# A change to a kernel

A Trainium2 kernel in raw Bass. Each change is traced through the code before it is run; then its result is given, and at the end why.

## The inputs

From the reference program:

~~~python
D_MODEL = 1024
BATCH = 1
SEQ = 512
DEPTH = 1
GRID_W = 64
CTX_LEN = 256
SSD_EXPAND = 2
D_INNER = SSD_EXPAND * D_MODEL
SSD_HEADDIM = 64
SSD_HEADS = D_INNER // SSD_HEADDIM
SSD_GROUPS = 4
SSD_STATE = 128
SSD_CONV = 5
SSD_CHUNK = 128
D_BC = SSD_GROUPS * SSD_STATE
D_XBC = D_INNER + 2 * D_BC
POOL_WINDOWS = (2, 4, 8, 16)
POOL_WIDTH = D_MODEL
POOL_GROUPS = len(POOL_WINDOWS)
POOL_GROUP_DIM = POOL_WIDTH // POOL_GROUPS
IN_SPLITS = (D_INNER, D_INNER + D_XBC, D_INNER + D_XBC + 2 * SSD_HEADS,
             D_INNER + D_XBC + 2 * SSD_HEADS + POOL_WIDTH)
IN_COLS = IN_SPLITS[-1] + 2 * D_MODEL
MOE_GROUPS = 4
MOE_EXPERTS_PER_GROUP = 8
MOE_EXPERTS = MOE_GROUPS * MOE_EXPERTS_PER_GROUP
MOE_TOP_K = 2
D_EXPERT = 512
MOE_BLOCK = 256
DEEPNORM_ALPHA = (2.0 * DEPTH) ** 0.25
DEEPNORM_BETA = (8.0 * DEPTH) ** -0.25
NORM_EPS = 1e-5
HEAD_DIM = 64
ATTN_HEADS = 8
ATTN_WIDTH = ATTN_HEADS * HEAD_DIM
ROPE_DIM = HEAD_DIM // 4
ROPE_THETA = 500000.0
HG_HEADS = 4
def setup_inputs(seed=0):
    out = dict(first_inputs(seed))
    for name, value in second_inputs(seed + 1).items():
        if name != "x":
            out[name + "_2"] = value
    return out
def setup_inputs(seed=0):
    import zlib
    import numpy as np
    out = dict(_drawn_inputs(seed))
    spreads = {}
    factors = {'ctx': 3.192,
     'conv_b': 4.468,
     'd_skip': 3.529,
     'b_router_group': 4.961,
     'b_router_expert': 6.749,
     'ffn1_norm_2': 5.463,
     'mix_norm_2': 3.493,
     'q_norm_2': 8.0,
     'k_norm_2': 8.0,
     'hg_out_norm_2': 7.486,
     'ffn2_norm_2': 7.761}
    for name, (base, spread) in spreads.items():
        noise = np.random.default_rng([zlib.crc32(name.encode()), seed]).standard_normal(out[name].shape)
        drawn = base * np.exp(spread * noise) if base else spread * noise
        out[name] = __import__('jax').numpy.asarray(drawn.astype(out[name].dtype))
    for name, factor in factors.items():
        out[name] = (out[name] * factor).astype(out[name].dtype)
    return out
~~~

## The kernel

This version passes the check below. Parts that the changes do not touch are left out, as marked.

~~~python
from contextlib import ExitStack
import numpy as np
import concourse.bass as bass
from concourse import mybir
F32 = mybir.dt.float32
FR = mybir.dt.float32r
I32 = mybir.dt.int32
U32 = mybir.dt.uint32
ALU = mybir.AluOpType
ACT = mybir.ActivationFunctionType
AX = mybir.AxisListType
ALPHA = 2.0 ** 0.25
# ... lines 13 to 20 left out
NHL = 5
# ... lines 22 to 38 left out
NPC = _n
PR_DTB, PR_ALOG, PR_SKIP, PR_RB = 0, 64, 128, 160
NPR = 196
# ... lines 42 to 64 left out
NKM = _n
# ... lines 66 to 93 left out
        self.of = {}
# ... lines 95 to 98 left out
        self.of[key] = i
# ... lines 100 to 120 left out
class Plan:
    def __init__(self, events):
        self.keys = [(key, kind) for what, key, kind in events if what == "take"]
        self.slot, self.before, self.half, self.half_before = [], [], [], []
        self.taken, self.done, self.lends, self.backs = {}, {}, [], []
        self.index = {key: n for n, (key, _kind) in enumerate(self.keys)}
        self.raw_free, self.half_free = [(i, None) for i in range(NRAW)], [(i, None) for i in range(NHL)]
# ... lines 128 to 184 left out
class ExpertTiles:
    def __init__(self, nc, small, source, slots, at, halves, loads, hi_made, lo_made, pe_out, kept=False):
        self.nc, self.small, self.source, self.slots, self.halves = nc, small, source, slots, halves
        self.loads, self.w_hi, self.w_lo, self.pe_out = loads, hi_made, lo_made, pe_out
        self.at, self.before, had = at, [], {}
# ... lines 190 to 238 left out
    def part(self, h):
        n, p = self.part_of[h]
        i = h % NHL
        return self.halves[:, i, 0, :], self.halves[:, i, 1, :], self.raw(n)[:, 1024 * p:1024 * p + 1024], n
    def hi(self, act, end):
        while self.hi_made < end:
# ... lines 245 to 247 left out
            if h >= NHL:
                act.wait_ge(*self.pe_out.when(("part", h - NHL)))
# ... lines 250 to 270 left out
        self.place, self.before, self.opened, self.numbers = {}, {}, {}, {}
# ... lines 272 to 311 left out
    def __init__(self, pe_out, dve_out, act_out, gathered, scattered, kept=None):
        self.kept = kept
        self.pe_out, self.dve_out, self.act_out = pe_out, dve_out, act_out
# ... lines 315 to 321 left out
        self.nc, self.I, self.source, self.slots, self.halves = nc, I, source, slots, halves
        self.loads, self.w_hi, self.w_lo, self.pe_out = loads, w_hi, w_lo, pe_out
# ... lines 324 to 405 left out
            if self.plan.keys[n][1] == "quad":
                self.quads.ready(act, *self.plan.keys[n][0])
            else:
                act.wait_ge(*self.loads[self.plan.slot[n]].when(n))
            if self.plan.half_before[n] is not None:
                act.wait_ge(*self.pe_out.when(("used", self.plan.half_before[n])))
            self.nc.scalar.activation(hi, raw, ACT.Copy).then_inc(*self.w_hi.next(n))
    def lo(self, dve, *key, taken=False, itself=False):
        while self.lo_made < (self.upto(key) if itself else self.end(key, taken)):
            n = self.lo_made
            self.lo_made += 1
            if self.plan.keys[n][1] not in ("split", "quad"):
                continue
            hi, lo, raw = self.views(n)
            dve.wait_ge(*self.w_hi.when(n))
            self.nc.vector.tensor_tensor(lo, raw, hi.bitcast(F32), ALU.subtract).then_inc(*self.w_lo.next(n))
def build(nc, I, outT, counted):
    first = counted is None
    counted = counted or {}
    made = {}
    ctx = ExitStack()
    with ctx:
        def sem(name):
            return ctx.enter_context(nc.semaphore(name))
        def signal(name, step=1):
            made[name] = Signal(sem(name), counted.get(name, {}), step)
            return made[name]
        psum = Banks([ctx.enter_context(nc.psum_tensor(f"bank{i}", [128, 512], F32)) for i in range(8)],
                     counted.get("banks", {}))
        pe, dve, act, pool, sp = (Engine(e) for e in (nc.tensor, nc.vector, nc.scalar, nc.gpsimd, nc.sync))
        pe_out, dve_out, act_out, pool_out = (signal(n) for n in ("pe_out", "dve_out", "act_out", "pool_out"))
        w_hi, w_lo = signal("w_hi"), signal("w_lo")
        w_load = [signal(f"w_load{i}", 16) for i in range(NRAW)]
        w_early = [signal(f"w_early{i}", 16) for i in range(NMORE)]
        x_load = [signal(f"x_load{i}", 16) for i in range(8 + NPAIR)]
        x_hi, x_lo = signal("x_hi"), signal("x_lo")
        params_in, consts_in, x_again, ctx_in = (signal(n, 16) for n in ("params_in", "consts_in", "x_again", "ctx_in"))
        sel_in = signal("sel_in", 16)
        swap_in = [signal(f"swap_in{i}", 16) for i in range(2)]
        q_load = [signal(f"q_load{i}", 16) for i in range(6)]
        q_sum = [signal(f"q_sum{i}", 16) for i in range(6)]
        x_in = [signal(f"x_in{i}", 16) for i in range(2)]
        spilled = [signal(f"spilled{i}", 16) for i in range(2)]
        z_in = [signal(f"z_in{i}", 16) for i in range(2)]
        yz_out = [signal(f"yz_out{i}", 16) for i in range(2)]
        fetched = [signal(f"fetched{i}", 16) for i in range(4)]
        h2_out, tables_in, scattered, result_out = (signal(n, 16) for n in ("h2_out", "tables_in", "scattered", "result_out"))
        counts_in = signal("counts_in", 16)
        yz_in = [signal(f"yz_in{i}", 16) for i in range(6)]
        gathered = [signal(f"gathered{i}", 16) for i in range(2)]
        y_in = [signal(f"y_in{i}", 16) for i in range(4)]
        arena = ctx.enter_context(nc.sbuf_tensor("arena", [128, WORDS], F32))
        base = nc.sbuf_base - 4 * WORDS
        at = [0]
        def place(name, shape, dt=F32, off=None):
            w = 1
            for x in shape[1:]:
                w *= x
            o_ = at[0] if off is None else off
            w = (w + 7) // 8 * 8
            if off is None:
                at[0] += w
            assert o_ + w <= WORDS, (name, o_ + w)
            return nc.alloc_sbuf_tensor_at(name, shape, dt, offset=base + 4 * o_)
        cur = [0]
        def here(name, shape, dt=F32):
            w = 1
            for x in shape[1:]:
                w *= x
            t_ = place(name, shape, dt, off=cur[0])
            cur[0] += (w + 7) // 8 * 8
            return t_
        def phase(start):
            cur[0] = start
        ZD = nc.dram_tensor("z_scratch", (16, 128, 512), F32, kind="Internal").ap()
        GD = nc.dram_tensor("g_scratch", (16, 128, 512), F32, kind="Internal").ap()
        UD = nc.dram_tensor("u_scratch", (4, 128, 4, 256), F32, kind="Internal").ap()
        YZD = nc.dram_tensor("yz_scratch", (16, 128, 512), F32, kind="Internal").ap()
        H2 = nc.dram_tensor("h2_scratch", (512, 1024), F32, kind="Internal").ap()
        YD = nc.dram_tensor("y_scratch", (1024, 1024), F32, kind="Internal").ap()
# ... lines 486 to 498 stand in the diff
        gi = place("gi", [128, 4, 8], U32)
        vi = place("vi", [128, 4, 8], U32)
        eidi = place("eidi", [128, NOV + 1], I32)
        ix = place("ix", [128, 2, NBLK], U32)
        ixs = place("ixs", [128, 2, NBLK], U32)
        WROW, WROWS = (place("WROW" + p, [128, NBLK]) for p in ("", "S"))
        eids = place("eids", [128, 32], I32)
        SQ = place("SQ", [128, 512])
        RA = place("RA", [128, 512])
        TMP_AT = at[0]
        TMP = [place(f"tmp{i}", [128, 512]) for i in range(6)]
        DEC = at[0]
        dec = place("dec", [128, 6, 64])
        acs2 = place("acs2", [128, 4, 2, 64])
        acs = acs2[:, :, 0, :]
        src = place("src", [128, 4, 64])
        eacs = place("eacs", [128, 4, 64])
        tw = place("tw", [128, 4, 64])
        etot = place("etot", [128, 4, 64])
        cw = place("cw", [128, 2, 64])
        ats = place("ats", [128, 512], FR)
        oneh = place("oneh", [128, 64, 1], FR)
        DEC_END = at[0]
        W0 = at[0]
        XT = place("XT", [128, 8, 512])
        W1 = at[0]
        phase(W1)
# ... lines 526 to 535 stand in the diff
        Y = here("Y", [128, 4, 512])
        SQ3 = here("SQ3", [128, 512])
        XS = here("XS", [128, 4, 512])
        BT = here("BT", [128, 512])
        CTt = here("CTt", [128, 512])
        Bt = here("Bt", [128, 4, 128])
        CBT = here("CBT", [128, 512])
        XC = here("XC", [128, 2, 512])
        Bc = here("Bc", [128, 2, 128])
        ST = [here(f"ST{d}", [128, 512]) for d in range(2)]
        XCW = here("XCW", [128, 2, 512])
        CA.append(here("CA2", [128, 776]))
        dg = here("dg", [128, 8])
        coef = here("coef", [128, 4, 8])
        FB = [here(f"FB{i}", [128, 512]) for i in range(2)]
        SC = here("SC", [128, 8, 32])
        assert cur[0] <= W0 + 4096 + 8192
        E4 = [[TMP[0], TMP[1]], [TMP[2], TMP[3]]]
        SE = [TMP[2], TMP[3]]
        DG = TMP[2]
        MROW = XCW[:, 0, :]
        TQ = [TMP[4], TMP[5]]
# ... lines 558 to 564 stand in the diff
        UU = [[here(f"U{i}{p}", [128, 4, 256], FR) for p in "hl"] for i in range(2)]
        phase(AT)
        YPh = here("YPh", [128, 8, 512], FR)
        YPl = here("YPl", [128, 8, 512], FR)
        DD = [[here(f"D{i}{p}", [128, 2, 512], FR) for p in "hl"] for i in range(2)]
        EARLY_YZ, SPARE = 6, 3
        phase(AT + 8192)
        YZB = [here(f"YZB{i}", [128, 512]) for i in range(EARLY_YZ)]
        phase(AT + 8192)
        YHs = here("YHs", [128, SPARE, 512], FR)
        YLs = here("YLs", [128, SPARE, 512], FR)
        phase(AT + 8192)
        MGs = here("MGs", [128, 4, 2, 512], FR)
# ... lines 578 to 593 stand in the diff
        pairs.append(here("pair3", [128, 2048]))
        assert cur[0] <= AT + 8192
        phase(AT + 8192)
        pairs = [here(f"pair{i}", [128, 2048]) for i in range(2)] + pairs
        XGs = place("XGs", [128, 4, 128], off=W1)[:, :, :]
        GTs_last = XG[0][:, 0:256].rearrange("p (k n) -> p k n", k=2)
        GTs = place("GTs", [128, 2, 128], off=EARLY_YI + 512)[:, :, :]
        ht_pairs = [place(f"ht_pair{i}", [128, 2048], off=HT_AT + 2048 * i) for i in range(4)]
        tmp_pair = place("tmp_pair", [128, 2048], off=TMP_AT + 1024)
# ... lines 603 to 610 stand in the diff
        TTl = here("TTl", [128, 3, 4, 256], FR)
        quad_slots = [here(f"quad{i}", [128, 1024])[:, :] for i in range(4)]
        quad_slots += [place(f"quad{i}", [128, 1024], off=DEC + 1024 * (i - 4))[:, :] for i in (4, 5)]
        BS = place("BS", [128, 8, 512], off=W1 + 2048)
        phase(W1)
# ... lines 616 to 622 stand in the diff
        AL = here("AL", [128, 1280])
        CS = here("CS", [128, 2, 512])
        PT = [here(f"PT{i}", [128, 4, 128]) for i in range(2)]
        MS = [here(f"ms{i}", [128, 8]) for i in range(3)]
        PB = [TMP[0], TMP[1], here("PB2", [128, 512])]
        AL_AT = [0, 128, 384, 768]
        SWAPPED = [TMP[5], PB[2]]
        phase(DEC)
        GG, EX, ATT, HGB = (here("hg" + n_, [128, 512])[:, :] for n_ in "abcd")
        RN = here("RN", [128, 512])
        assert cur[0] <= DEC_END
        phase(DEC)
        RC = here("RC", [128, 4, 512])
        assert cur[0] <= DEC_END
        phase(DEC)
        PICK = here("PICK", [128, 512], FR)
        YOh, YOl = (here("YO" + p, [128, 8, 128], FR) for p in "hl")
        assert cur[0] <= DEC_END
        phase(DEC)
        IDR = here("IDR", [128, 384], FR)
        SHIFT = [IDR[:, 128:384], IDR[:, 0:256]]
        ZZ = here("ZZ", [128, 8, 64])
        RR = here("RR", [128, 1024])
        MU_STD = here("MU_STD", [128, 512])
        assert cur[0] <= DEC_END
        QS = [EX, GG]
        QD, KD, KW, FF = TMP[2][:, :], TMP[3][:, :], TMP[4][:, :], TMP[5][:, :]
        KWT = RA[:, :].rearrange("p (t n) -> p t n", t=4)
        REC = SQ[:, :]
        SS = [CS[:, i // 4, (i % 4) * 128:(i % 4 + 1) * 128] for i in range(8)]
        phase(AT2)
        MXh = here("MXh", [128, 8, 512], FR)
        MXl = here("MXl", [128, 8, 512], FR)
        ro = [0]
        def rc(*shape):
            w = 1
            for x in shape:
                w *= x
            v = rt[:, ro[0]:ro[0] + w]
            ro[0] += w
            assert ro[0] <= 5500
            if len(shape) == 2:
                return v.rearrange("p (a b) -> p a b", a=shape[0])
            if len(shape) == 3:
                return v.rearrange("p (a b c) -> p a b c", a=shape[0], b=shape[1])
            return v
        lg, g8, gm, m32, lm, vm = rc(4, 36), rc(4, 8), rc(4, 8), rc(4, 32), rc(4, 32), rc(4, 8)
        OH, ohs, ga, ex, wt = rc(4, 2, 32), rc(4, 32), rc(4, 1), rc(4, 2), rc(4, 8)
        cnt, ove, send, sst, t32, eid, rk = rc(32), rc(32), rc(32), rc(32), rc(32), rc(NOV + 1), rc(4, 32)
        X, Y_, Q, R1, BL = rc(4, 2), rc(4, 2), rc(4, 2), rc(4, 2), rc(4, 2)
        PRD = rc(4, 2, 32)
        earlier = rc(5, 32)
        LE = rc(NOV, 32)
        SBA = rc(8, 128)
        SBB = rc(8, 2, NBLK)
        fl = rc(2, NBLK)
        em = rc(2, NBLK)
        SBW = rc(8, NBLK)
        GWB = rc(128)[0:36, :]
        bgv, slv, pbi, hi15, bgs, dia, tsl, esl = (rc(32) for _i in range(8))
        hn, scol, SL = rc(1), rc(1), rc(4, 2)
        RANK = rc(128)
        ixf = rc(2, NBLK)
        ROW0 = rc(4, 128)
        aa = TMP[5][:, 0:384].rearrange("p (t h) -> p t h", t=6)
        dtr, ab, e_, u_, l_ = (TMP[i][:, 0:384] for i in range(5))
        hgb = sm[:, 0:16].rearrange("p (k j) -> p k j", j=2)
        hg_, hb_ = hgb[:, :, 0], hgb[:, :, 1]
        ag_, ab_ = sm[:, 16:24], sm[:, 24:32]
        gw = sm[0:64, 72:74]
        lw = sm[:, 16:40]
        dc = sm[:, 40:48]
        gn_, bn_ = sm[:, 48:56], sm[:, 56:64]
        rtok = sm[:, 64:72]
        tok31 = sm[:, 74:75]
        mm, transpose = nc.tensor.matmul, nc.tensor.transpose
        activation = nc.scalar.activation
        tensor_tensor, tensor_scalar = nc.vector.tensor_tensor, nc.vector.tensor_scalar
        scalar_tensor_tensor = nc.vector.scalar_tensor_tensor
        def K(name, w=128, p=128):
            return km[0:p, KM[name]:KM[name] + w]
        def C(name, i, w=1):
            return pc[:, PC[name] + i:PC[name] + i + w]
# ... lines 706 to 714 left out
        ring = Weights(nc, I, lambda k: resolve(I, k),
                       [raw[:, i, :] for i in range(NRAW)] + [early[:, i, :] for i in range(NMORE)], HLB,
# ... lines 717 to 729 left out
        def keep_busy(bank, n):
            for _i in range(n):
                ins = mm(bank[:, :], K("ident"), km[:, 0:512], start=True, stop=True)
# ... lines 733 to 768 left out
        def pe_start():
# ... lines 770 to 782 left out
            pe.wait_ge(*consts_in.when("pr"))
# ... lines 784 to 868 left out
        def pe_scan(gap):
# ... lines 870 to 880 left out
            pe.wait_ge(*consts_in.when("pr"))
            pe.wait_ge(*act_out.when("dtc"))
            for i in range(6):
                ins = transpose(bank[:, i * 64:(i + 1) * 64], CA[0][0:64, cols(i)], K("ident", 64, 64))
# ... lines 885 to 909 left out
            def place_chunk(kind, xc):
                ca = CA[PLACE[xc]]
# ... lines 912 to 916 left out
            for g in range(4):
# ... lines 918 to 957 left out
                for step in range(4):
                    cs_ = (step, 3 - step)
                    for d in range(2):
                        bank = psum.take(pe, ("off", g, step, d))
# ... lines 962 to 965 left out
                        mm(bank[:, :], CTt[:, cols(cs_[d])], ST[d][:, :], start=True, stop=True).then_inc(
                            *pe_out.next(("off", g, step, d)))
# ... lines 968 to 978 left out
                    for d in range(2):
                        psum.give(("off", g, step, d), dve_out, ("tq", g, step, d))
# ... lines 981 to 1210 left out
        def first_ranks(p):
            return km[:, KM["ident"] + 64 * (p % 2):KM["ident"] + 64 * (p % 2) + 32]
# ... lines 1213 to 1227 left out
        def pe_experts(tiles, psum, S, blocks):
# ... lines 1229 to 1255 left out
            def small_gate_up(j):
                pe.wait_ge(*S.act_out.when(("xg", j, 0)))
                bank = psum.take(pe, ("gu", j))
                for a in range(2):
                    n0, gate = tiles.whole(pe, j, "eg", a, 4)
                    n1, up = tiles.whole(pe, j, "eu", a, 4)
                    for kk in range(4):
                        k = 4 * a + kk
                        x = XGs[:, k % 4, 64 * (k // 4):64 * (k // 4) + 64]
# ... lines 1265 to 1752 left out
        def act_start():
            s = KM["sel"]
            nc.scalar.dma_start(km[:, s:NKM], I["km"][:, s:NKM]).then_inc(*sel_in.next("sel"))
            act.wait_ge(*params_in.when("pc"))
# ... lines 1757 to 1770 left out
            nc.scalar.dma_start(km[:, 0:s], I["km"][:, 0:s]).then_inc(*consts_in.next("km"))
            nc.scalar.dma_start(pr[:, :], I["pr"]).then_inc(*consts_in.next("pr"))
# ... lines 1773 to 1784 left out
        def act_scan(gap):
            ring.hi(act, "wdt", 0)
            act.wait_ge(*pe_out.when("dt"))
            activation(CA[0][0:64, 0:512], psum["dt"][0:64, :], ACT.Copy).then_inc(*act_out.next("dt"))
            act.wait_ge(*pe_out.when("dtc"))
            activation(CA[0][0:64, 512:768], psum["dtc"][0:64, 0:256], ACT.Copy).then_inc(*act_out.next("dtc"))
# ... lines 1791 to 1800 left out
            activation(sm[:, 0:64], pr[:, PR_ALOG:PR_ALOG + 64], ACT.Exp).then_inc(*act_out.next("alog"))
# ... lines 1802 to 1811 left out
            act.wait_ge(*consts_in.when("pr"))
            activation(ats[:, :], psum["ats"][:, :], ACT.Copy).then_inc(*act_out.next("ats"))
            for i in range(2):
                p = slice(64 * i, 64 * i + 64)
                activation(oneh[p, :, 0], km[p, KM["ident"] + 64 * i:KM["ident"] + 64 * i + 64], ACT.Copy).then_inc(
# ... lines 1817 to 1831 left out
            for g in range(4):
                made = []
                for kind, xc in ORDER[g]:
# ... lines 1835 to 1840 left out
                    activation(CB[i][:, 2:514], psum[("conv", xc)][:, :], ACT.Copy).then_inc(*act_out.next(("in", xc)))
                    n = 512
                    if kind != "c":
                        n = 770
                        act.wait_ge(*pe_out.when(("convc", xc)))
                        activation(CB[i][:, 516:772], psum[("convc", xc)][:, 0:256], ACT.Copy).then_inc(
# ... lines 1847 to 1850 left out
                    ca = CA[PLACE[xc]][:, 0:n]
# ... lines 1852 to 2024 left out
        def act_experts(tiles, psum, S, blocks):
            def turn_in(j):
                if j:
                    act.wait_ge(*S.pe_out.when(("eu", j - 1, 3)))
                if tiles.small[j]:
                    act.wait_ge(*S.pe_out.when(("xg", j, 0)))
                    activation(XGs, psum[("xg", j, 0)][:, :].rearrange("p (k n) -> p k n", k=4), ACT.Copy).then_inc(
                        *S.act_out.next(("xg", j, 0)))
                    return
                for q in range(2):
                    if S.kept and j == 0 and q == 1:
                        tiles.hi(act, NHL)
# ... lines 2037 to 2381 left out
        def dve_modulation(blocks):
            dve.wait_ge(*pe_out.when(("turned", blocks[-1])))
            for b in blocks:
                tensor_tensor(mod[:, 4 * b:4 * b + 4, :],
                              psum[("turned", blocks[0])][:, 8 * b:8 * b + 8].rearrange("p (c j) -> p c j", j=2),
                              bc(pc[:, PC["b_ada"] + 4 * b:PC["b_ada"] + 4 * b + 4], 2), ALU.add).then_inc(
# ... lines 2388 to 2393 left out
        def dve_modulation_later():
            for b in range(4, 12):
                for a in range(4):
                    yield
                    if a == 3:
                        dve.wait_ge(*pe_out.when(("turned", b)))
                        tensor_tensor(mod[:, 4 * b:4 * b + 4, :],
                                      psum[("turned", b)][:, 0:8].rearrange("p (c j) -> p c j", j=2),
                                      bc(pc[:, PC["b_ada"] + 4 * b:PC["b_ada"] + 4 * b + 4], 2), ALU.add).then_inc(
# ... lines 2403 to 2429 left out
        def dve_start():
            nc.vector.memset(SC[:, :, :], 0.0).then_inc(*dve_out.next("sc0"))
            dve.wait_ge(*params_in.when("pc"))
# ... lines 2433 to 2454 left out
            for i in range(2):
                nc.vector.memset(CB[i][:, :], 0.0).then_inc(*dve_out.next("pad"))
# ... lines 2457 to 2478 left out
        def dve_scan(gap):
# ... lines 2480 to 2484 left out
            dve.wait_ge(*consts_in.when("pr"))
            tensor_tensor(dtr.rearrange("p (t h) -> p t h", t=6), psum["dtT"][:, 0:384].rearrange("p (t h) -> p t h", t=6),
                          pr[:, PR_DTB:PR_DTB + 64].unsqueeze(1).to_broadcast([128, 6, 64]), ALU.add).then_inc(
# ... lines 2488 to 2549 left out
            for g in range(4):
                made = []
                for kind, xc in ORDER[g]:
                    ring.lo(dve, "wxbc", xc, taken=True)
                    m = chunks.index((kind, xc))
                    ca, cb = CA[PLACE[xc]], CB[m % 2]
# ... lines 2556 to 2602 left out
                tensor_tensor(coef[:, :, :], coef[:, :, :],
                              pr[:, PR_SKIP + 8 * g:PR_SKIP + 8 * g + 8].unsqueeze(1).to_broadcast([128, 4, 8]),
# ... lines 2605 to 2612 left out
                for step in range(4):
                    cs_ = (step, 3 - step)
                    if step < 3:
# ... lines 2616 to 2620 left out
                        for d in range(2):
                            dve.wait_ge(*pe_out.when(("off", g, step, d)))
# ... lines 2623 to 2632 left out
                    for d in range(2):
                        dve.wait_ge(*pe_out.when(("off", g, step, d)))
                        if step:
                            dve.wait_ge(*pool_out.when(("y", g, step - 1, d)))
                        tensor_tensor(r8(TQ[d][:, :]), r8(psum[("off", g, step, d)][:, :]),
# ... lines 2638 to 2641 left out
                for h in range(8):
# ... lines 2643 to 2649 left out
                    if g == 3 and h in (3, 5, 7):
                        dve.wait_ge(*pe_out.when(("off", 3, 3, 1)))
# ... lines 2652 to 2802 left out
        def dve_router():
# ... lines 2804 to 2821 left out
            tensor_tensor(lg, psum["lgT"][:, 0:144].rearrange("p (t n) -> p t n", t=4),
                          pr[:, PR_RB:PR_RB + 36].unsqueeze(1).to_broadcast([128, 4, 36]), ALU.add).then_inc(
# ... lines 2824 to 2878 left out
            for b in range(2, OVB + 1):
# ... lines 2880 to 2884 left out
                else:
                    tensor_tensor(esl, km[:, KM["iota"] + 1:KM["iota"] + 33], pbi, ALU.subtract).then_inc(*dve_out.next())
# ... lines 2887 to 3473 left out
        def pool_scan():
            pool.wait_ge(*dve_out.when("sq0"))
            gating = iter(())
            for g in range(4):
                made = None
                for kind, xc in ORDER[g] + [(None, None)]:
                    next(gating, None)
                    if made and made[0] != "x":
# ... lines 3482 to 3484 left out
                        nc.gpsimd.tensor_copy(BT[:, :] if made[0] == "b" else CTt[:, :],
                                              CA[PLACE[made[1]]][:, 0:512]).then_inc(*pool_out.next((made[0] + "t", g)))
# ... lines 3487 to 3689 left out
        nc.sync.dma_start(pc[:, :], I["pc"]).then_inc(*params_in.next("pc"))
# ... lines 3691 to 3714 left out
        tiles = ExpertTiles(nc, [j > 1 and j % 2 == 0 for j in range(32)], weights,
                            raw_pairs + [p[:, :] for p in pairs + ht_pairs + [tmp_pair, dec_pair]],
                            [0, 1, *others_at, *15 * [0, 1, 4, 5, *others_at], 2, 3],
                            HLB, x_load, x_hi, x_lo, pe_out, kept=True)
# ... lines 3719 to 3747 left out
        S = Signals(pe_out, dve_out, act_out, gathered, scattered, kept=31)
# ... lines 3749 to 3757 left out
        engines = (pe, dve, act, pool, sp)
# ... lines 3759 to 3762 left out
        with nc.If(nov > 0):
# ... lines 3764 to 3776 left out
            tiles2 = ExpertTiles(nc, [False] * NOV, theirs, raw_pairs, 3 * NOV * [0, 1], HLB, o_load, o_hi, o_lo, o_pe)
# ... lines 3778 to 3841 left out
        table.update(tiles=ring.events, banks=psum.of, o_banks=psum2.of)
        assert first or table == counted, [n for n in table if table[n] != counted[n]]
# ... lines 3844 to 3863 left out
def _constants():
# ... lines 3865 to 3867 left out
    km = np.zeros((128, NKM), f)
    def put(name, a):
        a = np.asarray(a, f)
        km[:, KM[name]:KM[name] + a.shape[1]] = a
# ... lines 3872 to 3881 left out
    km[:, KM["mF"]:KM["mF"] + 128] = (n >= m).astype(np.uint32).view(f)
# ... lines 3883 to 3895 left out
    km[:, KM["hgm"]:KM["hgm"] + 128] = np.where((m // 64 == n // 64) & (m <= n), 1, 0).astype(np.uint32).view(f)
# ... lines 3897 to 3925 left out
    return {"km": km, "cs": cs, "al": c(al), "rst": c(rst), "pm": c(pm), "rc": rc}
def _lay_out(x):
# ... lines 3928 to 3930 left out
    pc = [_cols(a["b_ada"][0]), _cols(a["b_gate"][0]),
# ... lines 3932 to 3937 left out
    pr = np.concatenate([a["dt_bias"].reshape(-1), a["a_log"].reshape(-1), a["d_skip"].reshape(-1),
# ... lines 3939 to 3942 left out
    r = {
        "pc": np.ascontiguousarray(np.concatenate(pc, axis=1)),
        "pr": np.ascontiguousarray(np.broadcast_to(pr[None], (128, NPR))),
# ... lines 3946 to 3972 left out
~~~

## The check

Each version is built for the chip and then run in the instruction-level simulator with its race detector on. The run must end, and the outputs must be finite and agree with the reference within bounds. A version can fail by a data race, a semaphore race, a deadlock, NaN or inf, wrong values, a read of memory that it has not written, or a refusal by the build. The simulator fills memory that was never written with NaN and refuses most reads of bytes that still belong to an earlier tile. The race detector takes semaphore waits and drains, with what follows from them, as order. Queue order serves between TensorE's matmuls and transposes, except in the row-tile case below; on another engine it does not order a compute instruction's write after an earlier compute instruction's read, whatever the distance. It also counts as data races, when nothing orders them, two engines on one PSUM bank and 32-partition quadrant, reads included; two matmuls from different row tiles of one tiling mode into one bank and quadrant; and two Pool instructions in which different Q7 cores both read or both write the same 16 partitions, the cores being counted from each operand's start partition. A wait on an engine's compute instruction covers its earlier compute instructions. Most reads of SBUF or PSUM bytes last written under another tensor's name are refused, padding included.

## Change 1, to the kernel above

~~~diff
--- before.py
+++ after.py
@@ -486,13 +486,13 @@
         H2_BY_HALF = H2.rearrange("(i p) (h n) -> p i h n", p=128, h=2)
         H2_HALVES, YD_HALVES = (t.rearrange("r (h n) -> (r h) n", h=2) for t in (H2, YD))
         raw = place("raw", [128, NRAW, 1024])
+        HLB = place("HLB", [128, NHL, 2, 1024], FR)
+        km = place("km", [128, NKM])
+        pc = place("pc", [128, NPC])
+        pr = place("pr", [128, NPR])
         HT_AT = at[0]
         HTh = place("HTh", [128, 8, 512], FR)
         HTl = place("HTl", [128, 8, 512], FR)
-        km = place("km", [128, NKM])
-        pr = place("pr", [128, NPR])
-        HLB = place("HLB", [128, NHL, 2, 1024], FR)
-        pc = place("pc", [128, NPC])
         mod = place("mod", [128, 48, 2])
         sm = place("sm", [128, 80])
         wk = place("wk", [128, 4, 2])
@@ -526,10 +526,11 @@
         CTX = here("CTX", [128, 8, 256])
         early = here("early", [128, NMORE, 1024])
         phase(W0 + 4096 + 8192)
+        CB = [here(f"CB{i}", [128, 776]) for i in range(2)]
+        CA = [here(f"CA{i}", [128, 776]) for i in range(2)]
         HCh = here("HCh", [128, 8, 256], FR)
         HCl = here("HCl", [128, 8, 256], FR)
-        CB = [here(f"CB{i}", [128, 776]) for i in range(2)]
-        CA = [here(f"CA{i}", [128, 776]) for i in range(2)]
+        phase(cur[0] + 16)
         YZT = [here(f"YZT{i}", [128, 512]) for i in range(2)]
         SQ2 = here("SQ2", [128, 512])
         phase(W0)
@@ -558,7 +559,8 @@
         ZB = [SQ2, RA]
         phase(W1)
         ACC = here("ACC", [128, 8, 512])
-        AT = cur[0]
+        AT = cur[0] + 48
+        phase(AT)
         YL_ = here("YL_", [128, 8, 512], FR)
         YH = here("YH", [128, 8, 512], FR)
         phase(W0)
@@ -578,16 +580,17 @@
         phase(AT)
         MGt = here("MGt", [128, 4, 2, 512], FR)
         MG = [(MGs if k < 4 else MGt)[:, k % 4, :, :] for k in range(8)]
-        phase(W1 + 2048)
+        phase(W1 + 2064)
         HR = here("HR", [128, 4, 1024])
         rt = here("rt", [128, 5500])
         LGT = here("LGT", [36, 512])
         assert cur[0] <= AT + 8192
-        phase(W1)
+        phase(W1 + 16)
         XGh, XGl = (here("XG" + p, [128, 8, 128], FR) for p in "hl")
         XG = [here(f"XG{i}", [128, 1024]) for i in range(2)]
         YO = [here(f"YO{i}", [128, 1024]) for i in range(2)]
         pairs = [here("pair2", [128, 2048])]
+        phase(cur[0] + 16)
         EARLY_YI = cur[0]
         GT = here("GT", [128, 512])
         GTh, GTl = (here("GT" + p, [128, 4, 128], FR) for p in "hl")
@@ -603,8 +606,8 @@
         dec_pair = place("dec_pair", [128, 2048], off=DEC)
         phase(W1)
         YI = here("YI", [128, 4, 2, 1024])
-        assert cur[0] == EARLY_YI
-        phase(W1)
+        assert cur[0] <= EARLY_YI
+        phase(W1 + 32)
         FA = here("FA", [128, 6, 2, 512], FR)
         FAh, FAl = FA[:, :, 0, :], FA[:, :, 1, :]
         TTh = here("TTh", [128, 3, 4, 256], FR)
@@ -616,7 +619,8 @@
         HV = here("HV", [128, 4, 512])
         MX = here("MX", [128, 8, 512])
         RST = here("RST", [128, 512])
-        AT2 = cur[0]
+        AT2 = cur[0] + 48
+        phase(AT2)
         QT = here("QT", [128, 4, 512])
         KT = here("KT", [128, 4, 512])
         VV = here("VV", [128, 4, 512])
~~~

### Trace

1. The hunks, in order.
 - Hunk 1 reorders `HLB`, `km`, `pc`, `pr` before `HT_AT`.
 - Hunk 2 puts `CB`, `CA` before `HCh`, `HCl` and adds 16 words before `YZT`.
 - Hunk 3 moves `AT` up 48 words.
 - Hunk 4 moves `HR`, `rt`, `LGT` up 16, `XGh`…`pair2` up 16, and `EARLY_YI` up 32 in all.
 - Hunk 5 relaxes an assert from `==` to `<=` and moves `FA`, `TTh`, `TTl` and the first four quad slots up 32.
 - Hunk 6 moves `AT2` up 48.
 - No semaphore, bank, instruction, shape or dtype changes.

2. Does hunk 1 break a base address? `HT_AT = at[0]` still stands directly before `HTh`. `ht_pairs` cover `HT_AT` to `HT_AT + 8192`, which is `HTh` plus `HTl`, 4096 words each. The same tensors are summed with the same rounding to 8, so `mod` starts where it did. No printed line computes an address from `km`, `pr`, `HLB` or `pc`. This closes.

3. Hunk 2 in words from W0.
 - Before: `HCh` 12288..14336, `HCl` ..16384, `CB` ..17936, `CA` ..19488, `YZT` 19488..20512, `SQ2` ..21024.
 - After: `CB` 12288..13840, `CA` ..15392, `HCh` ..17440, `HCl` ..19488, gap to 19504, `YZT` ..20528, `SQ2` ..21040.
 - The top grows 16 words, or 64 bytes. `WORDS` is in left-out lines, so that total cannot be formed.

4. Do the padding columns of `CB` survive? `nc.vector.memset(CB[i][:, :], 0.0)` writes them under `CB`'s own name at the start. `CTX` begins at 4096 and `early` at 6144. With the scan buffers, the sum `Y` 2048, `SQ3` 512, `XS` 2048, `BT`, `CTt`, `Bt`, `CBT` 512 each, `XC` 1024, `Bc` 256, `ST` 1024, `XCW` 1024, `CA2` 776, `dg` 8, `coef` 32, `FB` 1024, `SC` 256 gives 12080, below 12288. The scan does not reach `CB`. The end of `early` depends on `NMORE`, left out; it met the same start, 12288, in the form of `HCh`.

5. Hunk 3: `ACC` ends at 8192 and `AT` = 8240. `YL_` is 8240..12336 and `YH` 12336..16432. `YH` used to cover the context halves and now covers `CB`, `CA` and part of `HCh`. Can it be written while the convolution still reads `CA`? `YL_` lies over `ST`, `XCW` and `CA2`, which the scan uses, and `ACC` lies over scan buffers too. `YH` is the partner of `YL_`, so its use likely belongs after the convolution, whose results the scan consumes. The exact waits are in left-out lines, but nothing printed opens a race.

6. Do the early loads hit `YZT`? `YZB` is 6 × 512 = 3072 words from `AT + 8192` = 16432, ending at 19504. `YZT` starts at 19504. They touch without overlap; before, the end was 19456 against 19488. `YZB` lay on `CB`/`CA` and now lies on `HCh`/`HCl`. Those halves feed the context projections, whose last results the convolution consumes, so a gate on the end of the convolution also covers them.

7. `DD` is 4 × 1024 words after `YPl`: 16432..20528. `ZB = [SQ2, RA]`, and `SQ2` starts at 20528. Exact fit again. `MGs` and the two first `pairs` also end at 20528. `YHs` and `YLs` end at 19504. `UU` occupies 0..4096, below `ACC`.

8. Hunk 4, router: `HR` 6160..10256, `rt` 10256..15760 (5500 rounds to 5504), `LGT` to 16272, against a limit of `AT + 8192` = 16432. Expert side: `XGh`, `XGl` 4112..6160, `XG` ..8208, `YO` ..10256, `pair2` 10256..12304. So `YO` still ends where `rt` starts, and `XG` still starts where `HR` starts. `EARLY_YI` = 12320; `GT`, `GTh`, `GTl` reach 13856; `pair3` reaches 15904, under 16432. Its start relative to `rt` moves from 3584 to 3600, touching fewer early `rt` words. The assert closes.

9. `XGs` stays at W1, 4096..4608. It used to be the first half of `XGh` and now also owns 16 words before it. The small block writes it by `activation(XGs, ...)` before PE reads it, after `("eu", j - 1, 3)`. `GTs` sits at `EARLY_YI + 512`, the start of `GTh`, as before. `GTs_last` follows `XG[0]`.

10. `YI` is 4096..12288, below 12320, so it leaves `GT` alone for the kept block 31. A possible new contact: `YI[:, 1]` starts at 6144 and `XGl` now ends at 6160, and `YI[:, 3]` starts at 10240 where `YO[1]` ends at 10256. Could a gather reach `YI[:, 1]` while block 31 still reads `XGl`? `YI[:, 0]` covers both `XGh` and most of `XGl`, so its gather must already wait for the last gate/up read. Gathers issued after that wait inherit it. The scatters from `YO` have to finish before their rows can be gathered. The gather lines are left out, and no printed line shows another order.

11. Hunk 5, relative to W1: `FA` slots are 32 + 1024·i, ending at 6176. `BS` stays at 2048..6144. Slot 1 is 1056..2080 and now shares 32 words with `BS`, where only slots 2..5 did. Is `BS` live with slot 1? Being on slots 2..5 it could not live through full use of the ring. A partial overlap in time is conceivable, but the uses are left out. This remains the least certain place.

12. `TTh` 6176..9248, `TTl` ..12320, quads ..16416. Hunk 6: `AT2` = 6704, `QT`, `KT`, `VV` to 12848, `AL` to 14128, `CS` to 15152, `PT` to 16176, `MS` to 16200, `PB2` to 16712. Quad 0 still meets `VV` and `AL`; quad 1 `AL` and `CS`; quad 2 `CS` and `PT[0]`; quad 3 `PT`, `MS` and `PB2`. `MXl` ends at 14896, inside quad 2 as before. The same sets meet, so prefetch waits still cover them. `RST` ends at 6656, below `AT2`, and `BS` still coincides with `MX`.

13. All starts are multiples of 8 words, so every fp32 and fp32r operand stays aligned as the Trainium skill's SBUF page asks. Partition starts do not change, so engine quadrants do not.

14. Weighing: each boundary that can be computed fits, several exactly (19504, 20528, 10256). The riskiest new contact is `FA` slot 1 with the first 32 words of `BS`, then `YI[:, 1]` with the tail of `XGl`. The second is closed by the wait that `YI[:, 0]` needs; the first would be a data race if it failed. No printed line leads to a failure, so the forecast is a pass with moderate confidence.

Verdict before the run: it passes the check (chance of passing: 63 in 100).

### Result

The version failed with a data race.

~~~text
RaceCondition: Single-core race (core 0)
WRITE(YI_161) without proper synchronization with prior op READ(XGl_141) which is PE instruction #6102, but this WRITE is only synchronized with PE instructions through #6079. The current op is SDMA packets on HWDGE queue of SP (qSPDynamicHW) engines 0,1,2,3,4,5,6,7,8,9,10,11,12,13,14,15 (#350 on engine 0).
Prior Instruction I-11977 :  PE Matmult out=[dt.float32@bank4_set:[[512, 128], [1, 512]]] in=[dt.float32r@HLB_50_set+512:[[10240, 128], [1, 512]], dt.float32r@XGl_141_set+896:[[1024, 128], [1, 128]]] start_tensor_calc=False stop_tensor_calc=False tile_size=(128, 128) tile_position=(0, 0) 
Current Instruction I-15298 :  SP DMACopy wait:S[pe_out]>=784 out=[dt.float32@YI_161_set+2048:[[8192, 128], [1, 2048]]] in=[dt.float32@y_scratch_set+262144:[[2048, 128], [1, 2048]]] queue=qSPDynamicHW mode=Copy oob_is_err=True cce_op=AluOpType.bypass single_packet=False ant_dge_precooked=True  update:S[y_in1]+=16
~~~

## Trying a fix

The write starts at element 2048 of `YI`, so it is `YI[:, 1]`, words 6144..8192. `XGl` runs 5136..6160; the read of PE #6102 takes its last 128 columns. They share 6144..6160. Before, `YI[:, 1]` lay on `XG` alone; its wait reaches PE only through #6079, so step 10's inherited wait does not exist. `phase(W1 + 16)` moved `XGh`…`pair2`, but `YI` stayed at W1. `YI` needs the same 16 words, which also cures its contact with `YO[1]` and needs no later wait. The same slip twice more: `FA` slot 1 entered `BS` by 32 words, so `BS` and its twin `MX` move 32; `quad2` (18464) entered `pairs[0]` (to 18480), so quads start at `AT + 8192`.

~~~diff
--- before.py
+++ after.py
@@ -605,5 +605,5 @@
         tmp_pair = place("tmp_pair", [128, 2048], off=TMP_AT + 1024)
         dec_pair = place("dec_pair", [128, 2048], off=DEC)
-        phase(W1)
+        phase(W1 + 16)
         YI = here("YI", [128, 4, 2, 1024])
         assert cur[0] <= EARLY_YI
@@ -613,8 +613,9 @@
         TTh = here("TTh", [128, 3, 4, 256], FR)
         TTl = here("TTl", [128, 3, 4, 256], FR)
+        phase(AT + 8192)
         quad_slots = [here(f"quad{i}", [128, 1024])[:, :] for i in range(4)]
         quad_slots += [place(f"quad{i}", [128, 1024], off=DEC + 1024 * (i - 4))[:, :] for i in (4, 5)]
-        BS = place("BS", [128, 8, 512], off=W1 + 2048)
-        phase(W1)
+        BS = place("BS", [128, 8, 512], off=W1 + 2080)
+        phase(W1 + 32)
         HV = here("HV", [128, 4, 512])
         MX = here("MX", [128, 8, 512])
~~~

`YI` becomes 4112..12304: its four parts lie exactly on `XGh`/`XGl`, `XG`, `YO` and `pair2`, below `EARLY_YI` at 12320. `BS` and `MX` lie exactly on `FA` slots 2..5, and quads 0 to 3 on the first two pairs. `PB2` then ends at 20840, below `SQ2`'s end at 21040. What remains is `FA` standing 16 words above `YI`; it likely follows every read of `YI`. A fault in left-out waits could still show, but a pass is more likely. Chance of passing: 77 in 100.

The patched version passed the check.

The run confirms the 16-word move of `YI`; the patched version was not run on a chip. It cures the fault by restoring the exact overlay, adds no wait and takes back no shift. The moves of `BS`, `MX` and the quads share the run with it: their overlaps were real, but no message showed a race there, and none was tested alone. That `FA` follows every read of `YI` is a guess at left-out lines. The list of what remains was also too short: `FA` slot 5 ends at 10272 and newly shares 16 words with `pair2` and `rt`, and `HV` ends at 6176 and newly shares 16 words with `HR`. The check found no race there, but the lines that order those uses are left out.

## Why change 1 failed

In the kernel before the change `XGl` ended at 6144, exactly where `YI[:, 1]` began, so that DMA had no `XGl` bytes to protect. Its wait likely guarded the earlier reads of the `XG` buffers.

The Trainium skill's big-picture page calls unsynchronised concurrent access to the same memory a real hazard, so a chip could multiply overwritten `XGl` words on an unlucky schedule (not run).

The trace in hindsight. Step 10 found the exact contact, "`YI[:, 1]` starts at 6144 and `XGl` now ends at 6160", then closed it with "Gathers issued after that wait inherit it."

That assumed `YI[:, 0]` is loaded before `YI[:, 1]` and lends it its wait. No printed line shows that order. The transfer is also a plain `DMACopy` from `y_scratch`, not a gather.

The separate signals `y_in{i}` for four loads and the old exact boundary should have kept the question open: `YI[:, 1]` formerly covered `XG` alone, whose reads can finish before those of `XGl`. Step 14 repeated the false closure and ranked this contact below `FA` slot 1 against `BS`, for which no run showed a race.

Step 10's other contact, `YI[:, 3]` with the tail of `YO[1]`, was real as an overlap and is also gone in the patched version, which starts `YI[:, 3]` at 10256. Step 12 compared the quads with the attention buffers but not with the first two `pairs`, and so missed the 16 words that `quad2` newly shared with `pairs[0]`. Step 11 set `FA` against `BS` only and missed the 32 words that slot 5 newly shared with `RST`; the patch moves `RST` up 32 as well.

To carry over. When overlaid buffers are shifted by unequal amounts, list every pair that newly shares even a few words, and show for each that the later write is ordered after the earlier use, by its own wait or by a wait or an explicit drain that is shown to come before it; a neighbouring slice's wait counts only if the issue order is shown.
